# A change to a kernel

A Trainium2 kernel in raw Bass. Each change is traced through the code before it is run; then its result is given, and at the end why.

## The inputs

From the reference program:

~~~python
D_MODEL = 1024
BATCH = 1
SEQ = 512
DEPTH = 2
DEC_BATCH = 1
DEC_SEQ = 32
PAST_LEN = 512
CHUNK = 64
N_RET_HEADS = 4
RET_DK = 128
RET_DV = 256
RET_ROPE_THETA = 10000.0
N_DIFF_HEADS = 8
DIFF_HD = 64
DIFF_ROT = DIFF_HD // 4
ROPE_THETA = 500000.0
Q_BLOCK = 128
D_FF = 2816
CONV_W = 3
EPS = 1e-6
RET_QK = N_RET_HEADS * RET_DK
RET_V = N_RET_HEADS * RET_DV
DIFF_W = N_DIFF_HEADS * 2 * DIFF_HD
SPLITS = (RET_QK, RET_QK, RET_V, RET_V, DIFF_W, DIFF_W, DIFF_W, D_MODEL, D_MODEL)
IN_W = sum(SPLITS)
kernel_name = 'hybrid_retention_diffattn_streaming_step'
_drawn_inputs = setup_inputs
def setup_inputs(seed: int = 0) -> dict:
    key = jax.random.key(seed)
    ks = jax.random.split(key, 24)
    def nrm(k, shape, scale):
        return jax.random.normal(k, shape, jnp.float32) * scale
    return {
        'x_prompt': nrm(ks[0], (BATCH, SEQ, D_MODEL), 1.0),
        'x_sample': nrm(ks[1], (DEC_BATCH, DEC_SEQ, D_MODEL), 1.0),
        'cache_k': nrm(ks[2], (DEPTH, DEC_BATCH, PAST_LEN, N_DIFF_HEADS, 2 * DIFF_HD), 1.0),
        'cache_v': nrm(ks[3], (DEPTH, DEC_BATCH, PAST_LEN, N_DIFF_HEADS, 2 * DIFF_HD), 1.0),
        'state_ret': nrm(ks[4], (DEPTH, DEC_BATCH, N_RET_HEADS, RET_DK, RET_DV), 0.5),
        'state_conv': nrm(ks[5], (DEPTH, DEC_BATCH, CONV_W - 1, 2 * D_FF), 1.0),
        'norm1_g': 1.0 + nrm(ks[6], (DEPTH, D_MODEL), 0.05),
        'w_in': nrm(ks[7], (DEPTH, D_MODEL, IN_W), D_MODEL ** -0.5),
        'ret_norm_g': 1.0 + nrm(ks[8], (DEPTH, RET_DV), 0.05),
        'q_norm_g': 1.0 + nrm(ks[9], (DEPTH, DIFF_HD), 0.05),
        'k_norm_g': 1.0 + nrm(ks[10], (DEPTH, DIFF_HD), 0.05),
        'lambda_q1': nrm(ks[11], (DEPTH, DIFF_HD), 0.1),
        'lambda_k1': nrm(ks[12], (DEPTH, DIFF_HD), 0.1),
        'lambda_q2': nrm(ks[13], (DEPTH, DIFF_HD), 0.1),
        'lambda_k2': nrm(ks[14], (DEPTH, DIFF_HD), 0.1),
        'diff_norm_g': 1.0 + nrm(ks[15], (DEPTH, 2 * DIFF_HD), 0.05),
        'w_branch_a': nrm(ks[16], (DEPTH, RET_V, D_MODEL), RET_V ** -0.5),
        'w_branch_b': nrm(ks[17], (DEPTH, DIFF_W, D_MODEL), DIFF_W ** -0.5),
        'w_out': nrm(ks[18], (DEPTH, D_MODEL, D_MODEL), D_MODEL ** -0.5),
        'norm2_g': 1.0 + nrm(ks[19], (DEPTH, D_MODEL), 0.05),
        'w_up': nrm(ks[20], (DEPTH, D_MODEL, 2 * D_FF), D_MODEL ** -0.5),
        'conv_w': nrm(ks[21], (DEPTH, CONV_W, 2 * D_FF), CONV_W ** -0.5),
        'conv_b': nrm(ks[22], (DEPTH, 2 * D_FF), 0.02),
        'w_down': nrm(ks[23], (DEPTH, D_FF, D_MODEL), D_FF ** -0.5),
    }
def setup_inputs(seed=0):
    import zlib
    import numpy as np
    out = dict(_drawn_inputs(seed))
    spreads = {}
    factors = {'conv_b': 2.787}
    for name, (base, spread) in spreads.items():
        noise = np.random.default_rng([zlib.crc32(name.encode()), seed]).standard_normal(out[name].shape)
        drawn = base * np.exp(spread * noise) if base else spread * noise
        out[name] = __import__('jax').numpy.asarray(drawn.astype(out[name].dtype))
    for name, factor in factors.items():
        out[name] = (out[name] * factor).astype(out[name].dtype)
    return out
~~~

## The kernel

This version passes the check below. Parts that the changes do not touch are left out, as marked.

~~~python
from contextlib import ExitStack, contextmanager
import numpy as np
import concourse.bass as bass
from concourse import mybir
F32 = mybir.dt.float32
F32R = mybir.dt.float32r
ALU = mybir.AluOpType
ACT = mybir.ActivationFunctionType
AX = mybir.AxisListType.X
ds = bass.ds
P = 128
DEPTH = 2
D_MODEL = 1024
SEQ = 512
DEC = 32
PAST = 512
TOK = SEQ + DEC
HALF = TOK // 2
NT = SEQ // P
TILES = NT + 1
# ... lines 21 to 27 left out
KC = D_MODEL // P
UC = 256
# ... lines 30 to 32 left out
FB = FT // 2
# ... lines 34 to 62 left out
        np.eye(P, dtype=f), rc.reshape(P, -1), rs.reshape(P, -1), dc.reshape(P, -1), dsn.reshape(P, -1),
# ... lines 64 to 86 left out
        self.phase = "P"
# ... lines 88 to 95 left out
        self.layer, self.phase, self.index, self.here, self.waited = None, "end", None, {}, {}
# ... lines 97 to 99 left out
        self.phase, self.here, self.last, self.waited = phase, {}, None, {}
# ... lines 101 to 116 left out
    def at(self, sem, key=None, k=None):
        if k is None:
            k = self.known.keys[(self.phase, sem, key)] if self.known else 1
        k = max(k, self.waited.get(sem, k))
        if sem in self.pending and k > self.waited[sem]:
            self.settle()
        self.waited[sem] = k
        self.pending.add(sem)
        if self.known is None:
            return self.handles(sem), 1
        c = self.known
        if self.phase == "P":
            return self.handles(sem), k
        value = c.per.get("P", {}).get(sem, 0) + k
        if self.phase == "end":
            return self.handles(sem), value + DEPTH * c.layer(sem)
        value += c.start(self.phase).get(sem, 0)
        if c.layer(sem):
            value = self.layer * c.layer(sem) + value
        each = c.per.get(self.phase, {}).get(sem, 0)
        if self.index is not None and each:
            value = self.index * each + value
        return self.handles(sem), value
    def own(self):
        sem, k = self.last or (self.step, self.here.get(self.step, 0))
        return self.at(sem, k=k)
    def up(self, sem, key=None, n=1):
        self.pending.clear()
        self.here[sem] = self.here.get(sem, 0) + n
        if key is not None:
            assert (self.phase, sem, key) not in self.seen.keys, (self.phase, sem, key)
            self.seen.keys[(self.phase, sem, key)] = self.here[sem]
        if n == 1:
            self.last = (sem, self.here[sem])
        return self.handles(sem), n
# ... lines 152 to 159 left out
def program(nc, A, known):
# ... lines 161 to 163 left out
    with ctx:
# ... lines 165 to 171 left out
        acc = sb("acc", [P, TOK])
# ... lines 173 to 182 left out
        hl1 = sb("hl1", [P, KC, 2, TOK], F32R)
        xs = sb("xs", [P, KC, 2, DEC], F32R)
# ... lines 185 to 189 left out
        at = 0
# ... lines 191 to 213 left out
        rstd = sb("rstd", [P, 60])
        ssr = sb("ssr", [P, TILES, RET_HEADS])
        rest = sb("rest", [DEC, UC])
# ... lines 217 to 222 left out
        rawq = sb("rawq", [P, TILES, UC], F32, base)
        rk = rawq
        with ExitStack() as s:
            qz = sb("qz", [P, 2, 2 * TOK], F32, s)
            kdT = sb("kdT", [P, 2, TOK], F32, s)
            vd = sb("vd", [P, TILES, UC], F32, s)
            rawk = sb("rawk", [P, TILES, UC], F32, s)
# ... lines 230 to 238 left out
            sums = sb("sums", [P, 2, 2], F32, s)
# ... lines 240 to 250 left out
        with ExitStack() as s:
# ... lines 252 to 254 left out
            hl2 = sb("hl2", [P, KC, 2, TOK], F32R, s)
# ... lines 256 to 258 left out
            up = sb("up", [P, 2, 2, GP + 2], F32, s)
# ... lines 260 to 264 left out
        ps = ctx.enter_context(nc.psum_tensor("ps", [P, 4096], F32))
# ... lines 266 to 272 stand in the diff
            return ps[0:rows, BANK[bank] + off:BANK[bank] + off + n]
        UNITS = dict(S=1, D=4, R=11, M=16, F=FB + KC, G=FB + KC)
        FIRST = dict(S=0, D=1, R=17, M=28, F=44, G=55)
        LEN = dict(S=[UNIT], D=[UNIT] * 4, R=[UNIT] * 11, M=[UNIT] * 16, F=[UNIT] * FB + [DU] * KC, G=[UNIT] * FB + [DU] * KC)
# ... lines 277 to 290 left out
        def column(l, v):
            return vecs[:, ds(l, 1), v:v + 1].rearrange("p a b -> p (a b)")
        NORM2, RET_G, NEXT_NORM1 = KC, 2 * KC, 2 * KC + 3
        CUT = [(c, None) for c in range(KC - 1)] + [(KC - 1, 0), (KC - 1, 1)]
# ... lines 295 to 305 left out
        def sync_program(S):
# ... lines 307 to 368 left out
            e.wait_ge(*S.at("kv_out", k=0))
# ... lines 370 to 372 left out
            e.wait_ge(*S.at("w_ready", k=0))
        def pool_program(S):
            e = S.e
            def lo(phase, j):
                n = prep_len(phase, j)
                s = slot(phase, j)
# ... lines 379 to 384 stand in the diff
                e.tensor_tensor(rstd[:, at:at + n], ms[:, at:at + n], mhalf[:, at:at + n], ALU.pow).then_inc(
                    *S.up("pool_step", ("rstd", key)))
            def norm_power(bank):
                e.wait_ge(*S.at(f"dve_free_{bank}", "mean"))
                e.tensor_tensor(rs1[:, :], ms5[:, :], mhalf[:, 0:TILES], ALU.pow).then_inc(*S.up("rs_ready", "rstd"))
            S.prime("w_ready", 2)
            S.prime("pool_step", 1)
            e.memset(mhalf[:, :], -0.5).then_inc(*S.up("pool_step"))
            e.memset(one[:, :], 1.0).then_inc(*S.up("pool_step", "one"))
            lo("P", 0)
            with S.layers() as l:
                with S.body("S"):
# ... lines 397 to 399 left out
                    e.memset(rawq[:, NT, :], 0.0).then_inc(*S.up("pool_step", "zeroed"))
                    e.memset(rawk[:, NT, :], 0.0).then_inc(*S.up("pool_step"))
                    e.memset(odif[:, NT, :], 0.0).then_inc(*S.up("pool_step"))
                    e.memset(nmax[:, :, :], 0.0).then_inc(*S.up("pool_step"))
                    e.wait_ge(*S.own())
                    S.settle()
                    e.memset(qz[DIFF_HD:P, :, 0:TOK], 0.0).then_inc(*S.up("pool_step"))
                    e.wait_ge(*S.own())
# ... lines 408 to 414 stand in the diff
                    lo("D", 2)
                    power(20, "k")
                    lo("D", 3)
                    lo("D", 4)
                with S.body("R"):
                    for j in range(1, UNITS["R"] + 1):
                        lo("R", j)
                        if j % 3 == 2:
                            h = j // 3
                            e.wait_ge(*S.at("dve_step", ("ms", "ret", h)))
                            e.tensor_tensor(rsr[:, :], msr[:, :], mhalf[:, 0:TILES], ALU.pow).then_inc(*S.up("pool_step", ("rstd", "ret", h)))
# ... lines 426 to 440 left out
        def pe_program(S):
# ... lines 442 to 455 left out
            def mm_bank():
                tile[0] += 1
                return f"mm{(tile[0] - 1) % 2}"
# ... lines 459 to 464 left out
            def t_tile(j, col, half, X, act=0, dve=0, bank=None, chunk=None, last=None):
# ... lines 466 to 469 left out
                for c in range(KC):
                    w0 = c * UC + col * P
                    hi, lo = (X[:, c, v, half * HALF:(half + 1) * HALF] for v in (0, 1))
                    wh, wl = whi[:, s, w0:w0 + P], wlo[:, s, w0:w0 + P]
                    if chunk:
                        chunk(c, half)
                    e.matmul(out, wh, hi, start=(c == 0), stop=False)
                    e.matmul(out, wh, lo, start=False, stop=False)
                    ins = e.matmul(out, wl, hi, start=False, stop=(c == KC - 1))
                keys = [("T", j, col, half)] + ([("end", j)] if (col and half if last is None else last) else [])
# ... lines 480 to 486 stand in the diff
                ins.then_inc(*S.up("st_ready", "stats"))
            def spread(bank, other):
                acquire(other)
                acquire(bank, dve=1)
                e.wait_ge(*S.at("rs_ready", "rstd" if S.phase == "F" else None, None if S.phase == "F" else 0))
                for m in range(TILES):
                    r = ROWS[m]
# ... lines 494 to 501 stand in the diff
                    for c in range(KC):
                        hi, lo = (X[:, c, v, m * P:(m + 1) * P] for v in (0, 1))
                        wh, wl = (w[:, slot(S.phase, j), c * UC:(c + 1) * UC] for w in (whi, wlo))
                        if chunk:
                            chunk(c, int(m > 1))
                        e.matmul(out, hi, wh, start=(c == 0), stop=False)
                        e.matmul(out, hi, wl, start=False, stop=False)
                        ins = e.matmul(out, lo, wh, start=False, stop=(c == KC - 1))
                    ready(ins, ("N", j, m))
                else:
                    out = pv(bank, 2 * DEC, UC)
                    for c in range(KC):
                        st = XS[:, c, :, :].rearrange("p v s -> p (v s)")
# ... lines 515 to 527 stand in the diff
                        after(m)
# ... lines 529 to 535 left out
            S.prime("o_ready", 1)
            S.prime("t_ready", 1)
            S.prime("s_ready", 1)
            e.wait_ge(*S.at("pool_step", "one"))
# ... lines 540 to 549 stand in the diff
                            out = pv(S_BANKS[m], P, UC)
                            hi, lo = (hl1[:, c, v, m * P:(m + 1) * P] for v in (0, 1))
                            wh, wl = (w[:, 0, c * UC:(c + 1) * UC] for w in (whi, wlo))
                            e.matmul(out, hi, wh, start=(c == 0), stop=False)
                            e.matmul(out, hi, wl, start=False, stop=False)
# ... lines 555 to 560 stand in the diff
                        st = xs[:, c, :, :].rearrange("p v s -> p (v s)")
# ... lines 562 to 572 stand in the diff
                        for c in range(NT):
                            ins = e.transpose(pv("t", P, P, c * P), kc_n[:, c, :], ident)
                        ins.then_inc(*S.up("t_ready", ("kc", hh)))
                    def queries(m):
                        if m == 1:
                            e.wait_ge(*S.at("tables", k=0))
# ... lines 579 to 585 stand in the diff
                        for kind, t, c in FILL[filled[0]:filled[0] + n]:
                            u = 2 if kind == "g" else 3
                            if (t, c) == (0, 0) and kind != "s":
                                e.wait_ge(*S.at("w_ready", k=u))
# ... lines 590 to 593 left out
                            if kind == "g":
                                out = pv(bank, P, HALF)
                                w0 = c * UC + (t // 2) * P
                                hi, lo = (hl1[:, c, v, (t % 2) * HALF:(t % 2 + 1) * HALF] for v in (0, 1))
# ... lines 598 to 602 left out
                            elif kind == "q":
                                out = pv(bank, P, UC)
                                hi, lo = (hl1[:, c, v, t * P:(t + 1) * P] for v in (0, 1))
# ... lines 606 to 649 left out
                    def weighted(n):
# ... lines 651 to 657 left out
                        else:
# ... lines 659 to 663 left out
                            ins.then_inc(*S.up("t_ready", ("a", n)))
                    def values(n):
                        hh, ib = steps[n]
                        acquire("o", act=1)
# ... lines 668 to 688 stand in the diff
                            scores(n + 2)
                        fill(FILL_SHARE[n])
# ... lines 691 to 761 left out
                with S.body("M"):
                    start()
                    tile[0] = 0
                    def t_unit(j, X, act=0, dve=0, before=None, chunk=None):
                        e.wait_ge(*S.at("w_ready", k=j))
                        for t in range(4):
                            if before:
                                before(t)
                            t_tile(j, t // 2, t % 2, X, act, dve, bank=M_BANKS[t], chunk=chunk)
                    def ret_chunk(c):
                        if c == 0:
                            e.wait_ge(*S.at("act_step", k=0))
                        feature_transposes(lambda m: oret[0:ROWS[m], c, m, :], f"s{c % 2}", ("ret", c), 1, 1)
# ... lines 775 to 788 stand in the diff
                        if c == KC - 2:
                            e.wait_ge(*S.at("dve_free_s0", ("lo", "dif", KC - 2)))
                        if c == KC - 1:
                            e.wait_ge(*S.at("dve_free_s1", ("lo", "dif", KC - 1)))
                    for u in range(4):
                        t_unit(8 + u, hl1, dve=1, chunk=dif_ready if u == 0 else None)
                    def merged(c, half):
                        if c == 0:
                            e.wait_ge(*S.at("dve_step", ("lo", "mer", 10, 3)))
# ... lines 798 to 801 left out
                def feed_forward(phase):
                    start()
                    for j in range(FB):
                        e.wait_ge(*S.at("w_ready", k=j))
                        for t in range(4):
                            t_tile(j, 1 - t // 2, t % 2, hl1, dve=1 + t % 2, bank=UP_BANKS[j % 2][t], last=(t == 3),
                                   chunk=half_ready if phase == "F" and j == 0 and t < 2 else None)
# ... lines 809 to 818 left out
                    def down(u, half, k0, k1):
# ... lines 820 to 825 left out
                        for k in range(k0, k1):
                            wh, wl = (w[:, s, k * P:(k + 1) * P] for w in (whi, wlo))
                            hi, lo = (act[:, k, v, a:a + width] for v in (0, 1))
# ... lines 829 to 848 left out
                with S.body("G"):
                    feed_forward("G")
        SOFF = [0, 512, 896, 1152]
# ... lines 852 to 863 stand in the diff
            e = S.e
            def hi(phase, j, part):
                n = prep_len(phase, j)
                s = slot(phase, j)
                if part == 0:
                    if phase != "P":
                        if j >= 2:
                            e.wait_ge(*S.at("mm_ready", ("end", j - 2)))
                        else:
                            e.wait_ge(*S.at("mm_ready", k=0))
                    if phase != "P":
                        e.wait_ge(*S.at(f"raw{s}", k=32 * (j // 2 + 1)))
                if phase == "P":
                    e.wait_ge(*S.at(f"first{part}", "in"))
                a, b = (0, n // 2) if part == 0 else (n // 2, n)
                e.activation(whi[:, s, a:b], raw[:, s, a:b], ACT.Copy).then_inc(*S.up("hi_ready", ("hi", j, part)))
# ... lines 880 to 889 left out
            def norm_hi(c, part, g):
                h = span(part)
                S.settle()
                e.activation(hl1[:, c, 0, h], x[:, c, h], ACT.Copy, scale=g).then_inc(*S.up("h_hi", ("hi", c, part)))
            def norm_square(c, part):
                h = span(part)
                if c == 0:
                    e.wait_ge(*S.at("st_ready", k=0))
                if c > 2:
                    e.wait_ge(*S.at("acc_ready", ("acc", c - 2)))
                e.activation(acc[:, h] if c == 0 else sq[:, c % 2, h], x[:, c, h], ACT.Square).then_inc(
                    *S.up("sq_ready", ("sq", c, part)))
            def norm_chunk(c, part, g):
                norm_hi(c, part, g)
                norm_square(c, part)
# ... lines 905 to 921 left out
            e.wait_ge(*S.at("pool_step", "one"))
            e.activation(hr[:, 0:1], one[:, :], ACT.Square).then_inc(*S.up("act_step"))
            e.wait_ge(*S.at("gains", "in"))
# ... lines 925 to 934 stand in the diff
            e.activation(aT[:, 0, 0:2 * DEPTH], aT[:, 0, 8:8 + 2 * DEPTH], ACT.Exp).then_inc(*S.up("act_step", key="lexp"))
            with S.layers() as l:
# ... lines 937 to 942 stand in the diff
                        e.activation(rawq[:, m, :], pv(S_BANKS[m], P, UC), ACT.Copy, scale=rs1[:, m:m + 1]).then_inc(
                            *S.up(f"act_free_{S_BANKS[m]}", ("q", m)))
                    rest_copy(S_BANKS[NT], ("N", 0, NT), None)
                with S.body("D") as p:
                    def square(buf, name):
                        e.wait_ge(*S.own())
# ... lines 949 to 964 stand in the diff
                            if m < NT:
                                e.wait_ge(*S.at("mm_ready", ("N", u, m)))
                                e.activation(buf[:, m, :], pv(bank, P, UC), ACT.Copy, scale=rs1[:, m:m + 1]).then_inc(
                                    *S.up(f"act_free_{bank}", (name, m)))
# ... lines 969 to 976 stand in the diff
                                e.wait_ge(*S.at("pool_step", k=0))
# ... lines 978 to 983 left out
                    e.wait_ge(*S.at("t_ready", ("kc", 0)))
                    e.activation(kcT[:, :], pv("t", P, PAST), ACT.Copy).then_inc(*S.up("act_free_t", ("kc", 0)))
                    cache_load(S, e, l, p, 1, "k")
# ... lines 987 to 993 stand in the diff
                                e.activation(mer[:, ds(p * 2 + tt // 2, 1), (tt % 2) * HALF:(tt % 2 + 1) * HALF].rearrange("p a b -> p (a b)"),
                                             pv(bank, P, HALF), ACT.Copy).then_inc(*S.up(f"act_free_{bank}", ("ga", tt)))
                                if tt == 3:
# ... lines 997 to 1003 stand in the diff
                                e.activation(rawq[:, tt, :], pv(bank, P, UC), ACT.Copy, scale=rs1[:, tt:tt + 1]).then_inc(
                                    *S.up(f"act_free_{bank}", ("q'", tt)))
                            else:
                                rest_copy("mm0", ("N", 3, NT), prev)
# ... lines 1008 to 1057 left out
                    exps(0)
# ... lines 1059 to 1065 stand in the diff
                        if n == 6:
                            e.wait_ge(*S.at("t_ready", ("kc", 1)))
# ... lines 1068 to 1229 left out
                def feed_forward(phase):
# ... lines 1231 to 1288 left out
                    hi(phase, FB + 1, 1)
# ... lines 1290 to 1296 stand in the diff
                        if phase == "G":
                            next_norm(u - 1, None)
                        if u == 2:
                            e.wait_ge(*S.at("dve_free_o", "cs"))
# ... lines 1301 to 1323 left out
        def dve_program(S):
# ... lines 1325 to 1329 left out
            def norm_mean(bank):
                e.wait_ge(*S.at("st_ready", "stats"))
                e.wait_ge(*S.own())
                e.tensor_scalar(ms5[:, 0:NT], pv(bank, P, NT), 1.0 / D_MODEL, EPS, ALU.mult, ALU.add).then_inc(
                    *S.up(f"dve_free_{bank}"))
                e.tensor_scalar(ms5[0:2 * DEC, NT:TILES], pv(bank, 2 * DEC, 1, NT), 1.0 / D_MODEL, EPS, ALU.mult, ALU.add).then_inc(
                    *S.up(f"dve_free_{bank}", "mean"))
# ... lines 1337 to 1341 left out
            def norm_lo(c, part, g):
# ... lines 1343 to 1345 left out
                e.scalar_tensor_tensor(out=hl1[:, c, 1, h], in0=x[:, c, h], scalar=g, in1=hl1[:, c, 0, h].bitcast(F32),
                                       op0=ALU.mult, op1=ALU.subtract).then_inc(*S.up("h_lo", ("lo", c, part)))
            def norm_sum(c, part):
# ... lines 1349 to 1361 stand in the diff
            for b in BANK:
# ... lines 1363 to 1366 left out
            e.memset(ssr[:, :, :], 1.0).then_inc(*S.up("dve_step", key="ones"))
# ... lines 1368 to 1376 stand in the diff
                e.wait_ge(*S.own())
                e.tensor_tensor(v[:, 0:2, :], v[:, 0:2, :], v[:, 2:4, :], ALU.mult).then_inc(*S.up("dve_step"))
# ... lines 1379 to 1389 left out
                e.tensor_tensor(lam[:, l:l + 1], lam[:, l:l + 1], lamc[:, l:l + 1], ALU.subtract).then_inc(*S.up("dve_step"))
# ... lines 1391 to 1393 left out
                e.tensor_copy(sgn[DEC:2 * DEC, l:l + 1], lam[0:DEC, l:l + 1]).then_inc(*S.up("dve_step"))
            for l in range(DEPTH):
                e.wait_ge(*S.own())
                e.tensor_tensor(gd[:, l:l + 1], vecs[:, l, 18:19], lamc[:, 2 + l:3 + l], ALU.mult).then_inc(*S.up("dve_step"))
            with S.layers() as l:
                def sample_sum(buf, bank, key, *name):
                    e.wait_ge(*S.at(f"act_free_{bank}", ("rest",) + key))
                    e.wait_ge(*S.own())
# ... lines 1402 to 1408 stand in the diff
                    sample_sum(rawq[0:DEC, NT, :], S_BANKS[NT], ("N", 0, NT), "q")
                with S.body("D") as p:
                    lreg = l
                    e.wait_ge(*S.at("pool_step", k=0))
# ... lines 1413 to 1418 left out
                    def qk_apply(buf, name, v, between=None):
                        e.wait_ge(*S.at("pool_step", ("rstd", name)))
                        b3 = buf[:, :, :].rearrange("p m (h d) -> p (m h) d", d=DIFF_HD)
                        e.wait_ge(*S.own())
                        e.tensor_tensor(b3, b3, rstd[:, 0:20].unsqueeze(2).broadcast_to([P, 20, DIFF_HD]), ALU.mult).then_inc(
                            *S.up("dve_step"))
                        e.wait_ge(*S.own())
                        e.tensor_tensor(b3, b3, qkg[:, ds(lreg, 1), v, :].broadcast_to([P, 20, DIFF_HD]), ALU.mult).then_inc(
                            *S.up("dve_step"))
                        if between:
                            between()
                        b4 = buf[:, :, :].rearrange("p m (h d) -> p m h d", d=DIFF_HD)
                        x1, x2 = b4[:, :, :, 0:8], b4[:, :, :, 8:16]
                        c, s = (t.unsqueeze(2).broadcast_to([P, TILES, 4, 8]) for t in (dcos, dsin))
                        t1, t2 = (rt[:, k, :].rearrange("p (m h d) -> p m h d", m=TILES, h=4) for k in (0, 1))
                        e.wait_ge(*S.own())
                        e.tensor_tensor(t1, x2, s, ALU.mult).then_inc(*S.up("dve_step"))
                        e.wait_ge(*S.own())
                        e.tensor_tensor(t2, x1, s, ALU.mult).then_inc(*S.up("dve_step"))
                        e.wait_ge(*S.own())
                        e.tensor_tensor(x1, x1, c, ALU.mult).then_inc(*S.up("dve_step"))
                        e.wait_ge(*S.own())
                        e.tensor_tensor(x2, x2, c, ALU.mult).then_inc(*S.up("dve_step"))
                        e.wait_ge(*S.own())
                        e.tensor_tensor(x1, x1, t1, ALU.subtract).then_inc(*S.up("dve_step"))
# ... lines 1444 to 1451 stand in the diff
# ... lines 1452 to 1455 left out
# ... lines 1456 to 1462 stand in the diff
                        b = n % 2
# ... lines 1464 to 1527 left out
                with S.body("R"):
                    for hh in range(RET_HEADS):
# ... lines 1530 to 1547 left out
                        e.tensor_tensor(t1, x2, s, ALU.mult).then_inc(*S.up("dve_step"))
                        e.wait_ge(*S.own())
                        e.tensor_tensor(t2, x1, s, ALU.mult).then_inc(*S.up("dve_step"))
                        e.wait_ge(*S.own())
                        e.tensor_tensor(x1, x1, c, ALU.mult).then_inc(*S.up("dve_step"))
                        e.wait_ge(*S.own())
                        e.tensor_tensor(x2, x2, c, ALU.mult).then_inc(*S.up("dve_step"))
                        e.wait_ge(*S.own())
                        e.tensor_tensor(x1, x1, t1, ALU.subtract).then_inc(*S.up("dve_step"))
                        e.wait_ge(*S.own())
                        e.tensor_tensor(x2, x2, t2, ALU.add).then_inc(*S.up("dve_step", key=("rope", hh)))
# ... lines 1559 to 1602 left out
                        e.tensor_tensor(sTs_x[:, :], pv("s0", DEC, DEC), decay[0:DEC, hh % 2, 0:DEC], ALU.mult).then_inc(
                            *S.up("dve_free_s0", ("sTs", hh)))
# ... lines 1605 to 1627 left out
                        e.tensor_scalar(msr[:, :], ssr[:, :, head], 1.0 / RET_DV, EPS,
                                        ALU.mult, ALU.add).then_inc(*S.up("dve_step", key=("ms", "ret", hh)))
                        e.wait_ge(*S.at("pool_step", ("rstd", "ret", hh)))
                        e.tensor_tensor(rsr[:, :], rsr[:, :], rs1[:, :], ALU.mult).then_inc(*S.up("dve_step", key=("rsr", hh)))
                with S.body("M"):
                    e.wait_ge(*S.at("act_free_o", k=0))
                    e.wait_ge(*S.at("act_free_t", k=0))
                    def sums_of_dif(q):
                        e.wait_ge(*S.at("act_step", ("sqd", q)))
                        e.wait_ge(*S.own())
# ... lines 1638 to 1646 stand in the diff
                            e.wait_ge(*S.own())
                            e.tensor_tensor(v, v, rs, ALU.mult).then_inc(
                                *S.up("dve_step", key=("odif", q) if m == NT else None))
# ... lines 1650 to 1679 left out
                    for j in (2, 3):
                        for t in range(4):
                            ret_lo(4 * (j - 2) + t)
# ... lines 1683 to 1690 stand in the diff
                            bank = M_BANKS[t]
                            c, h0 = 2 * u + t // 2, (t % 2) * HALF
                            if t % 2:
                                e.wait_ge(*S.at(f"act_free_s{c % 2}", ("dif", c)))
                                e.wait_ge(*S.own())
                                e.scalar_tensor_tensor(out=hl1[:, c, 1, :], in0=pv(f"s{c % 2}", P, TOK), scalar=gd[:, ds(l, 1)],
                                                       in1=hl1[:, c, 0, :].bitcast(F32), op0=ALU.mult, op1=ALU.subtract).then_inc(
# ... lines 1698 to 1701 left out
                            e.wait_ge(*S.own())
# ... lines 1703 to 1710 stand in the diff
                            bank = M_BANKS[t]
# ... lines 1712 to 1724 left out
                            e.scalar_tensor_tensor(out=hl2[:, c, 1, h0:h0 + HALF], in0=mer[:, c, h0:h0 + HALF], scalar=0.5, in1=hl2[:, c, 0, h0:h0 + HALF].bitcast(F32), op0=ALU.mult, op1=ALU.subtract).then_inc(
                                *S.up("dve_step", key=("lo", "mer", j, t)))
                    for n in range(2 * KC):
                        u, t = n // 4, n % 4
                        v = x[:, n // 2, (n % 2) * HALF:(n % 2 + 1) * HALF]
# ... lines 1730 to 1736 stand in the diff
                        k = f * FB + j + s * FT
                        return conv[:, ds(l, 1), v, k:k + 1]
                    def evict(j, s, half):
                        bank = UP_BANKS[j % 2][2 * (1 - s) + half]
                        e.wait_ge(*S.at("mm_ready", ("T", j, s, half)))
# ... lines 1742 to 1799 left out
                    for n in range(2 * KC):
# ... lines 1801 to 1806 left out
                        else:
                            v = x[:, c, HALF:SEQ]
                            e.tensor_tensor(v, v, pv(bank, P, SEQ - HALF), ALU.add).then_inc(*S.up(f"dve_free_{bank}"))
# ... lines 1810 to 1816 stand in the diff
                            e.wait_ge(*S.own())
                            e.tensor_copy(csT[:, :, :].rearrange("p a b -> p (a b)"), pv("o", 2 * FB, 4 * P)).then_inc(
                                *S.up("dve_free_o", "cs"))
# ... lines 1820 to 1905 left out
~~~

## The check

Each version is built for the chip and then run in the instruction-level simulator with its race detector on. The run must end, and the outputs must be finite and agree with the reference within bounds. A version can fail by a data race, a semaphore race, a deadlock, NaN or inf, wrong values, a read of memory that it has not written, or a refusal by the build. The simulator fills memory that was never written with NaN and refuses most reads of bytes that still belong to an earlier tile. The race detector takes semaphore waits and drains, with what follows from them, as order. Queue order serves between TensorE's matmuls and transposes, except in the row-tile case below; on another engine it does not order a compute instruction's write after an earlier compute instruction's read, whatever the distance. It also counts as data races, when nothing orders them, two engines on one PSUM bank and 32-partition quadrant, reads included; two matmuls from different row tiles of one tiling mode into one bank and quadrant; and two Pool instructions in which different Q7 cores both read or both write the same 16 partitions, the cores being counted from each operand's start partition. A wait on an engine's compute instruction covers its earlier compute instructions. Most reads of SBUF or PSUM bytes last written under another tensor's name are refused, padding included.

## Change 1, to the kernel above

~~~diff
--- before.py
+++ after.py
@@ -266,7 +266,7 @@
         BANK = dict(mm0=0, mm1=512, s0=1024, s0b=1536, s1=2048, s1b=2560, t=3072, o=3584)
         UP_BANKS = (("s0", "s1", "s0b", "s1b"), ("mm0", "mm1", "t", "o"))
         M_BANKS = ("mm0", "mm1", "t", "o")
-        S_BANKS = ("t", "o", "s0", "s1", "s0b")
+        S_BANKS = ("o", "s0", "s1", "s0b", "s1b")
         def down_bank(n):
             return ("mm0", "mm1", "t")[(n + 2) % 3]
         def pv(bank, rows, n, off=0):
@@ -379,6 +379,8 @@
                 for part, (a, b) in enumerate(((0, n // 2), (n // 2, n))):
                     e.wait_ge(*S.at("hi_ready", ("hi", j, part) if phase == "P" else None, None if phase == "P" else 2 * j - 1 + part))
                     ins = e.tensor_tensor(wlo[:, s, a:b], raw[:, s, a:b], whi[:, s, a:b].bitcast(F32), ALU.subtract)
+                    if part == 0 and (phase, j) in (("P", 0), ("G", UNITS["G"])):
+                        ins.then_inc(*S.up("w_half"))
                 ins.then_inc(*S.up("w_ready", ("lo", j)))
             def power(n, key, at=0):
                 e.wait_ge(*S.at("dve_step", ("ms", key)))
@@ -408,7 +410,7 @@
                     S.settle()
                     e.memset(qz[0:DIFF_HD, :, TOK:2 * TOK], 0.0).then_inc(*S.up("pool_step"))
                     lo("S", 1)
-                    norm_power("s1b")
+                    norm_power("t")
                 with S.body("D") as p:
                     lo("D", 1)
                     power(20, "q")
@@ -480,7 +482,10 @@
                 ready(ins, *keys)
             def stats(bank):
                 acquire(bank, dve=2)
-                e.wait_ge(*S.at("acc_ready", k=0))
+                if S.phase == "S":
+                    e.wait_ge(*S.at("acc_ready", ("acc", KC - 1)))
+                else:
+                    e.wait_ge(*S.at("acc_ready", k=0))
                 blocks = [(m, m * P, (m + 1) * P) for m in range(NT)] + [(NT, SEQ - DEC, TOK), (NT, SEQ, TOK)]
                 for m, a, b in blocks:
                     ins = e.matmul(pv(bank, b - a, 1, m), acc[:, a:b], one[:, :], start=True, stop=True)
@@ -494,8 +499,8 @@
                     ins = e.matmul(pv(bank, P, r, m * P), rs1[0:r, m:m + 1].broadcast_to([r, P]), ident[0:r, 0:r],
                                    start=True, stop=True)
                 ins.then_inc(*S.up("s_ready", "spread"))
-            def n_tile(j, m, X, XS, act=0, dve=0, chunk=None):
-                bank = mm_bank()
+            def n_tile(j, m, X, XS, act=0, dve=0, chunk=None, bank=None):
+                bank = bank or mm_bank()
                 acquire(bank, act, dve)
                 if m < NT:
                     out = pv(bank, P, UC)
@@ -515,13 +520,13 @@
                         e.matmul(out, st, whi[:, slot(S.phase, j), c * UC:(c + 1) * UC], start=(c == 0), stop=False)
                         ins = e.matmul(out, st, wlo[:, slot(S.phase, j), c * UC:(c + 1) * UC], start=False, stop=(c == KC - 1))
                     ready(ins, ("N", j, m), ("end", j))
-            def n_unit(j, X, XS, dve=False, before=None, after=None, chunk=None):
+            def n_unit(j, X, XS, dve=False, before=None, after=None, chunk=None, last_bank=None):
                 e.wait_ge(*S.at("w_ready", k=j))
                 for m in range(TILES):
                     if before:
                         before(m)
                     if m == NT:
-                        n_tile(j, m, X, XS, act=1, dve=1)
+                        n_tile(j, m, X, XS, act=1, dve=1, bank=last_bank)
                     else:
                         n_tile(j, m, X, XS, act=int(not dve), dve=int(dve), chunk=chunk if m in (0, 2) else None)
                     if after:
@@ -540,10 +545,12 @@
             with S.layers():
                 with S.body("S"):
                     start()
-                    e.wait_ge(*S.at("w_ready", k=0))
+                    e.wait_ge(*S.at("w_half", k=0))
                     for m in range(TILES):
                         acquire(S_BANKS[m], act=1, dve=int(m == NT))
                     for c in range(KC):
+                        if c == KC // 2:
+                            e.wait_ge(*S.at("w_ready", k=0))
                         for m in range(NT):
                             if m in (0, 2):
                                 half_ready(c, m // 2)
@@ -555,6 +562,8 @@
                             ins = e.matmul(out, lo, wh, start=False, stop=(c == KC - 1))
                             if c == KC - 1:
                                 ready(ins, ("N", 0, m))
+                        if c == KC - 2:
+                            stats("t")
                     e.wait_ge(*S.at("xs_ready", k=0))
                     out = pv(S_BANKS[NT], 2 * DEC, UC)
                     for c in range(KC):
@@ -562,11 +571,10 @@
                         e.matmul(out, st, whi[:, 0, c * UC:(c + 1) * UC], start=(c == 0), stop=False)
                         ins = e.matmul(out, st, wlo[:, 0, c * UC:(c + 1) * UC], start=False, stop=(c == KC - 1))
                     ready(ins, ("N", 0, NT), ("end", 0))
-                    stats("s1b")
                 with S.body("D"):
                     start()
                     tile[0] = 0
-                    n_unit(0, hl1, xs)
+                    n_unit(0, hl1, xs, last_bank="o")
                     def cached_keys(hh):
                         e.wait_ge(*S.at(f"cache_k{hh}", "in"))
                         acquire("t", act=1)
@@ -579,7 +587,7 @@
                             e.wait_ge(*S.at("dve_step", ("rope", "q")))
                             for hh in range(2):
                                 feature_transposes(lambda m: rawq[0:ROWS[m], m, hh * P:(hh + 1) * P], f"s{hh}", ("q", hh), 1, 2)
-                    n_unit(1, hl1, xs, after=queries)
+                    n_unit(1, hl1, xs, after=queries, last_bank="o")
                     cached_keys(0)
                     filled = [0, None]
                     def fill(n):
@@ -668,21 +676,23 @@
                         if ib < NT:
                             e.wait_ge(*S.at("act_free_t", ("aT", n)))
                             if n == 0:
-                                e.wait_ge(*S.at("act_free_mm0", ("v", 3)))
-                                e.wait_ge(*S.at("act_free_mm1", ("v", 2)))
+                                e.wait_ge(*S.at("act_free_mm1", ("v", 3)))
+                                e.wait_ge(*S.at("act_free_mm0", ("v", 2)))
                             for jb in range(ib + 1):
                                 ins = e.matmul(pv("o", P, HW), aT[:, n % 2, jb * P:(jb + 1) * P],
                                                vd[:, jb, hh * HW:(hh + 1) * HW], start=(jb == 0), stop=(jb == ib))
                         else:
                             e.wait_ge(*S.at("dve_free_t", ("aT", n)))
-                            e.wait_ge(*S.at("dve_free_mm1", ("rest", "v")))
+                            e.wait_ge(*S.at("dve_free_o", ("rest", "v")))
                             e.wait_ge(*S.at(f"cache_v{hh}", "in"))
                             for c in range(TILES):
                                 r = ROWS[c]
                                 v = vc_n[:, c, :] if c < NT else vd[0:DEC, NT, hh * HW:(hh + 1) * HW]
                                 ins = e.matmul(pv("o", DEC, HW), aTs[0:r, c, :], v, start=(c == 0), stop=(c == NT))
                         ins.then_inc(*S.up("o_ready", (hh, ib)))
+                    fill(FILL_MID)
                     scores(0)
+                    fill(FILL_MID)
                     scores(1)
                     for n in range(10):
                         if n + 2 < 10:
@@ -775,14 +785,20 @@
                     spread("s0", "s0b")
                     for j in range(4):
                         t_unit(j, hl1, dve=1, before=(lambda t, j=j: ret_chunk(4 * (j - 2) + t)) if j >= 2 else None)
-                    e.wait_ge(*S.at("dve_free_s0", ("lo", "ret", KC - 2)))
-                    e.wait_ge(*S.at("dve_free_s1", ("lo", "ret", KC - 1)))
+                    def ret_ready(c, half):
+                        if c == 0:
+                            e.wait_ge(*S.at("dve_free_s1", ("lo", "ret", KC - 3)))
+                        if c == KC - 2:
+                            e.wait_ge(*S.at("dve_free_s0", ("lo", "ret", KC - 2)))
+                        if c == KC - 1:
+                            e.wait_ge(*S.at("dve_free_s1", ("lo", "ret", KC - 1)))
                     def dif_chunk(c):
                         if c in (0, 4):
                             e.wait_ge(*S.at("dve_step", ("odif", c // 4)))
                         feature_transposes(lambda m: odif[0:ROWS[m], m, c * P:(c + 1) * P], f"s{c % 2}", ("dif", c), 1, 1)
                     for u in range(4):
-                        t_unit(4 + u, hl2, dve=1, before=lambda t, u=u: dif_chunk(2 * u + t // 2) if t % 2 else None)
+                        t_unit(4 + u, hl2, dve=1, before=lambda t, u=u: dif_chunk(2 * u + t // 2) if t % 2 else None,
+                               chunk=ret_ready if u == 0 else None)
                     def dif_ready(c, half):
                         if c == 0:
                             e.wait_ge(*S.at("dve_free_s1", ("lo", "dif", KC - 3)))
@@ -852,12 +868,13 @@
         FILL = ([("g", t, c) for t in range(4) for c in range(KC)] + [("q", t, c) for t in range(NT) for c in range(KC)]
                 + [("s", 0, c) for c in range(KC)])
         FILL_FIRST = 16
-        FILL_SHARE = (5, 5, 5, 5, 5, 5, 5, 5, 5, 5)
+        FILL_MID = 2
+        FILL_SHARE = (5, 5, 5, 4, 4, 5, 5, 5, 4, 4)
         FILL_DONE = {}
         for end in range(KC, len(FILL) + 1, KC):
             kind, t, _ = FILL[end - 1]
             FILL_DONE[(kind, t)] = ([-1] if end <= FILL_FIRST else []) + [
-                n for n in range(10) if FILL_FIRST + sum(FILL_SHARE[:n + 1]) >= end] + [10]
+                n for n in range(10) if FILL_FIRST + 2 * FILL_MID + sum(FILL_SHARE[:n + 1]) >= end] + [10]
         def filled_at(n):
             return [tile for tile, at in FILL_DONE.items() if at[0] == n]
         def act_program(S):
@@ -925,10 +942,8 @@
             for c, part in CUT:
                 e.wait_ge(*S.at(f"x_in{c}", "x"))
                 norm_hi(c, part, vecs[:, 0, c:c + 1])
-                if c in (2, 4):
-                    hi("P", 0, c // 2 - 1)
-            for c, part in CUT:
-                norm_square(c, part)
+                if c in (1, 3):
+                    hi("P", 0, c // 2)
             sample_copies()
             e.wait_ge(*S.at("params", "in"))
             e.wait_ge(*S.at("dve_step", "lamp"))
@@ -937,6 +952,9 @@
                 with S.body("S"):
                     hi("S", 1, 0)
                     hi("S", 1, 1)
+                    for c, part in CUT:
+                        e.wait_ge(*S.at("h_lo", k=0 if part else c - KC))
+                        norm_square(c, part)
                     e.wait_ge(*S.at("rs_ready", "rstd"))
                     for m in range(NT):
                         e.wait_ge(*S.at("mm_ready", ("N", 0, m)))
@@ -949,16 +967,13 @@
                         e.activation(prob[:, :, :].rearrange("p a b -> p (a b)")[:, 0:TILES * UC],
                                      buf[:, :, :].rearrange("p a b -> p (a b)"), ACT.Square).then_inc(
                                          *S.up("act_step", key=("sq", name)))
-                    for s in ("dve_step", "dve_free_o", "kv_out", "o_ready", "t_ready", "dve_free_mm0", "dve_free_s0b",
+                    for s in ("dve_step", "dve_free_o", "kv_out", "o_ready", "t_ready", "dve_free_mm0", "dve_free_s1b",
                               "act_free_mm0", "act_free_mm1", "act_free_t", "act_free_o", "act_free_s0", "act_free_s1"):
                         e.wait_ge(*S.at(s, k=0))
-                    square(rawq, "q")
                     prev = None
-                    t = 0
                     for u, (name, buf) in enumerate((("k", rawk), ("v", vd))):
                         for m in range(TILES):
-                            bank = f"mm{t % 2}"
-                            t += 1
+                            bank = f"mm{m % 2}" if m < NT else "o"
                             if m == 0:
                                 hi("D", u + 1, 0)
                                 hi("D", u + 1, 1)
@@ -969,8 +984,10 @@
                             else:
                                 rest_copy(bank, ("N", u, m), prev)
                                 prev = (f"dve_free_{bank}", ("rest", name))
+                            if u == 0 and m == 0:
+                                square(rawq, "q")
                             if u == 1 and m == 0:
-                                e.wait_ge(*S.at("dve_free_mm0", ("rest", "k")))
+                                e.wait_ge(*S.at("dve_free_o", ("rest", "k")))
                                 e.wait_ge(*S.at("dve_step", ("ss", "q")))
                                 square(rawk, "k")
                             if u == 1 and m == 2:
@@ -987,7 +1004,7 @@
                     def take_filled(n):
                         for kind, tt in filled_at(n):
                             if kind == "g":
-                                bank = f"mm{(10 + tt) % 2}"
+                                bank = f"mm{tt % 2}"
                                 e.wait_ge(*S.at("mm_ready", ("T", 2, tt // 2, tt % 2)))
                                 e.wait_ge(*S.own())
                                 S.settle()
@@ -997,7 +1014,7 @@
                                     hi("D", 4, 0)
                                     hi("D", 4, 1)
                             elif kind == "q":
-                                bank = f"mm{(14 + tt) % 2}"
+                                bank = f"mm{tt % 2}"
                                 e.wait_ge(*S.at("mm_ready", ("N", 3, tt)))
                                 if tt == 0:
                                     e.wait_ge(*S.at("s_ready", ("q", 1)))
@@ -1059,7 +1076,7 @@
                     e.wait_ge(*S.at("dve_step", ("rope", "k")))
                     kv_store(S, e, l, p, "k", rawk)
                     exps(1)
-                    e.wait_ge(*S.at("dve_free_mm1", ("rest", "v")))
+                    e.wait_ge(*S.at("dve_free_o", ("rest", "v")))
                     e.wait_ge(*S.own())
                     kv_store(S, e, l, p, "v", vd)
                     for n in range(10):
@@ -1290,7 +1307,7 @@
                     def next_norm(c, part):
                         n = 2 * c + (1 if part is None else part)
                         e.wait_ge(*S.at(f"dve_free_{down_bank(n)}", ("x", n)))
-                        norm_chunk(c, part, column(l, NEXT_NORM1 + c))
+                        norm_hi(c, part, column(l, NEXT_NORM1 + c))
                     for u in range(1, KC):
                         hi(phase, FB + u + 1, 0)
                         hi(phase, FB + u + 1, 1)
@@ -1349,13 +1366,14 @@
                 e.wait_ge(*S.at("sq_ready", ("sq", c, part)))
                 e.wait_ge(*S.own())
                 e.tensor_tensor(acc[:, :], acc[:, :], sq[:, c % 2, :], ALU.add).then_inc(*S.up("acc_ready", ("acc", c)))
-            def norm_behind(n, g):
+            def norm_behind(n, g, sums):
                 if n == 2 * KC - 1:
                     norm_lo(KC - 1, 1, g(KC - 1))
-                    norm_sum(KC - 1, 1)
+                    if sums:
+                        norm_sum(KC - 1, 1)
                 elif n >= 2 and n % 2 == 0:
                     norm_lo(n // 2 - 1, None, g(n // 2 - 1))
-                    if n > 2:
+                    if n > 2 and sums:
                         norm_sum(n // 2 - 1, None)
                     if n == 2 * KC - 2:
                         norm_lo(KC - 1, 0, g(KC - 1))
@@ -1368,9 +1386,6 @@
             e.wait_ge(*S.at("gains", "in"))
             for c, part in CUT:
                 norm_lo(c, part, vecs[:, 0, c:c + 1])
-            for c, part in CUT:
-                if c and part != 0:
-                    norm_sum(c, part)
             e.wait_ge(*S.at("lambdas", "in"))
             for l in range(DEPTH):
                 v = prob[:, l, 0:4 * DIFF_HD].rearrange("p (a b) -> p a b", a=4)
@@ -1402,7 +1417,10 @@
                     e.scalar_tensor_tensor(out=buf, in0=pv(bank, DEC, UC), scalar=rs1[0:DEC, NT:TILES], in1=rest[:, 0:UC],
                                            op0=ALU.mult, op1=ALU.add).then_inc(*S.up(f"dve_free_{bank}", ("rest",) + name))
                 with S.body("S"):
-                    norm_mean("s1b")
+                    for c, part in CUT:
+                        if c and part != 0:
+                            norm_sum(c, part)
+                    norm_mean("t")
                     e.wait_ge(*S.at("rs_ready", "rstd"))
                     e.tensor_scalar(hr[:, :], rs1[:, :], 0.5, None, ALU.mult).then_inc(*S.up("dve_step"))
                     e.wait_ge(*S.at("pool_step", "zeroed"))
@@ -1444,8 +1462,7 @@
                         e.wait_ge(*S.own())
                         e.tensor_tensor(x2, x2, t2, ALU.add).then_inc(*S.up("dve_step", key=("rope", name)))
                     qk_sums("q")
-                    qk_apply(rawq, "q", 0)
-                    sample_sum(rawk[0:DEC, NT, :], "mm0", ("N", 0, 4), "k")
+                    qk_apply(rawq, "q", 0, lambda: sample_sum(rawk[0:DEC, NT, :], "o", ("N", 0, 4), "k"))
                     qk_sums("k")
                     for hh in range(2):
                         e.wait_ge(*S.at("s_ready", ("q", hh)))
@@ -1456,7 +1473,7 @@
                         e.tensor_scalar(qz[DIFF_HD:P, hh, TOK:TOK + DEC], ps[DIFF_HD:P, BANK[f"s{hh}"] + SEQ:BANK[f"s{hh}"] + TOK], DIFF_HD ** -0.5, None, ALU.mult).then_inc(
                             *S.up(f"dve_free_s{hh}", key=("q1", hh)))
                     qk_apply(rawk, "k", 1)
-                    sample_sum(vd[0:DEC, NT, :], "mm1", ("N", 1, 4), "v")
+                    sample_sum(vd[0:DEC, NT, :], "o", ("N", 1, 4), "v")
                     steps = [(hh, ib) for hh in range(2) for ib in range(TILES)]
                     def maxes(n):
                         hh, ib = steps[n]
@@ -1638,9 +1655,10 @@
                         e.tensor_reduce(ss[:, q * 20:q * 20 + 20], squares_of_dif[:, :, :].rearrange("p m (h d) -> p (m h) d", h=4), AX, ALU.add).then_inc(
                             *S.up("dve_step", key=("ssd", q)))
                         mean(20, HW, f"dif{q}", q * 20)
-                    def scale_dif(q):
-                        e.wait_ge(*S.at("pool_step", ("rstd", f"dif{q}")))
-                        for m in range(TILES):
+                    def scale_dif(q, m0, m1):
+                        if m0 == 0:
+                            e.wait_ge(*S.at("pool_step", ("rstd", f"dif{q}")))
+                        for m in range(m0, m1):
                             r = ROWS[m]
                             v = odif[0:r, m, q * 512:(q + 1) * 512].rearrange("p (h d) -> p h d", h=4)
                             rs = rstd[0:r, q * 20 + m * 4:q * 20 + m * 4 + 4].unsqueeze(2).broadcast_to([r, 4, HW])
@@ -1683,8 +1701,12 @@
                             raw_gate(j, t)
                             if t % 2:
                                 kept_gate(2 * j + t // 2)
-                            if j == 3 and t == 0:
-                                scale_dif(0)
+                            if j == 2:
+                                scale_dif(0, t, t + 1)
+                            elif t == 0:
+                                scale_dif(0, NT, TILES)
+                            else:
+                                scale_dif(1, t - 1, t)
                     for u in range(4):
                         j = 4 + u
                         for t in range(4):
@@ -1703,8 +1725,8 @@
                             e.scalar_tensor_tensor(out=mer[:, c, h0:h0 + HALF], in0=mer[:, c, h0:h0 + HALF], scalar=1.0,
                                                    in1=pv(bank, P, HALF), op0=ALU.add, op1=ALU.mult).then_inc(
                                 *S.up(f"dve_free_{bank}", ("wa", u, t)))
-                            if u == 0 and t == 3:
-                                scale_dif(1)
+                            if u == 0 and t in (1, 3):
+                                scale_dif(1, 3 + t // 2, 4 + t // 2)
                     for u in range(4):
                         j = 8 + u
                         for t in range(4):
@@ -1730,7 +1752,7 @@
                         e.wait_ge(*S.at("mm_ready", ("T", 12 + u, t // 2, t % 2)))
                         e.wait_ge(*S.own())
                         e.tensor_tensor(v, v, pv(M_BANKS[t], P, HALF), ALU.add).then_inc(*S.up(f"dve_free_{M_BANKS[t]}", ("x", u, t)))
-                        norm_behind(n, lambda c: column(l, NORM2 + c))
+                        norm_behind(n, lambda c: column(l, NORM2 + c), True)
                 def feed_forward(phase):
                     f = GROUP[phase]
                     def w(v, j, s):
@@ -1810,7 +1832,7 @@
                             v = x[:, c, SEQ:TOK]
                             e.tensor_tensor(v, v, pv(bank, P, DEC, SEQ + 2 - HALF), ALU.add).then_inc(*S.up(f"dve_free_{bank}", ("x", n)))
                         if phase == "G":
-                            norm_behind(n, lambda c: column(l, NEXT_NORM1 + c))
+                            norm_behind(n, lambda c: column(l, NEXT_NORM1 + c), False)
                         if n == 2:
                             e.wait_ge(*S.at("o_ready", "cs"))
                             e.wait_ge(*S.at("cs_out", k=0))
~~~

### Trace

1. The hunks in order.
- `S_BANKS` becomes o, s0, s1, s0b, s1b.
- Pool `lo` raises a new `w_half` for (P,0) and (G,last). `norm_power` moves to "t".
- `stats` in S waits for ("acc", KC-1).
- `n_tile`/`n_unit` take a bank. S waits `w_half`, then `w_ready` at c=4, and `stats("t")` moves inside the loop.
- D sends the sample tiles of units 0 and 1 to "o".
- `values` has renamed waits, and `fill(FILL_MID)` goes before scores 0 and 1.
- M's `ret_ready` is a chunk callback.
- `FILL_SHARE` and `FILL_DONE` change.
- Act: P's hi order; the squares move from P and G into S; D's `square(rawq)` comes later; banks are renamed; `next_norm` does only `norm_hi`.
- DVE: sums move into S; `sample_sum` k goes inside `qk_apply`; `scale_dif` is split.

2. `w_half`: is the count right? P raises it once and each layer's G once, through `("G", UNITS["G"])`. PE waits with k=0 in S, which gives 1 + layer·1: layer 0 needs 1, layer 1 needs 2. Only Pool raises it. Coverage: n is KC·UC = 2048, part 0 is 0..1023, which is c=0..3 at `c * UC`. PE waits `w_ready` at `c == KC // 2` = 4. whi part 0 is covered because Pool waited `hi_ready` for that part first. P's `if c in (1, 3): hi("P", 0, c // 2)` gives parts 0 and 1. Closed.

3. Squares in S: is x complete? `e.wait_ge(*S.at("h_lo", k=0 if part else c - KC))`. A phase of `norm_lo` raises h_lo nine times, in the order c=0..6, (7,0), (7,1). With nine before S, c=0 waits for 9-8=1, c=6 for 7, (7,0) for 8, (7,1) for 9. In G, `norm_behind` does lo(6) then lo(7,0) at n=14 and lo(7,1) at n=15, the same order. Each lo follows the adds into its x chunk on DVE, and the semaphore covers those earlier instructions. For layer 0 Act itself waited `x_in`.

4. Reuse of acc and sq. At c=0 Act waits `st_ready` k=0, so the last stats, which read acc, are done. Those stats had waited for all of `acc_ready`, so the old readers of both sq slots are done when c=1 and c=2 write. From c=3 the wait is ("acc", c-2): c=7 needs acc 5, which used sq[1]. DVE's loop `if c and part != 0` sums c=1..6 and (7,1), seven sums. PE's ("acc", 7) is the seventh, inside phase S, and the key is no longer raised in P or G (`sums` False). M passes True, and `stats` in other phases keeps k=0. Where sq lies is left out, so its neighbours in memory cannot be settled from the printed lines.

5. Can S deadlock? PE after c=6 stops at stats until acc 7. DVE begins S with these sums and needs only `sq_ready`. Act needs hi("S",1), whose mm wait is k=0, and earlier h_lo. None of these needs PE's c=7. Then st_ready → `norm_mean("t")`, two `dve_free_t`, matching `acquire(bank, dve=2)` → Pool `norm_power("t")` → `rs_ready` → Act copies. PE goes on meanwhile to c=7. The chain is acyclic. Bank t is not in the new `S_BANKS`, so stats and the open accumulation groups share no bank, as the Trainium skill's page on PSUM requires when a first matmul clears its bank's bits.

6. D's start: `square(rawq)` reads copies freed on o, s0, s1, s0b, but the wait list names no `act_free_s0b`. Is the m=3 copy unordered? The list has `dve_free_s1b`. The DVE `sample_sum` behind it waited for Act's rest copy on s1b, which is later on Act than the s0b copy, so a wait on it covers that copy. In addition `square` now follows the first rawk copy and waits `S.own()`. Ordered both ways.

7. Bank o in D. PE unit 0: m=0..3 on mm0, mm1, mm0, mm1, m=4 on o. Unit 1 is the same, since a given bank does not advance `tile[0]`. Act uses `f"mm{m % 2}" if m < NT else "o"`. Fills then start at tile 8: g tt → mm{tt%2}, q at 12 → mm{tt%2}, s at 16 → mm0, which agrees with `rest_copy("mm0", ...)`. `values(0)` waits act_free_mm1 ("v",3) and mm0 ("v",2): right parities.

8. Cycle through o? PE unit 1 m=4 needs ("rest","k"). DVE does that inside `qk_apply(rawq)` after the second multiply, needing Pool's rstd q, which needs Act's square after unit 0 m=0, and Act's rest copy of (0,4). The queries at m=1 of unit 1 need rope q, later on DVE but dependent only on those. Act's u=1, m=0 waits ("rest","k") after its own rest copy. `rest` is refilled for v only after `prev` = ("rest","k"). For the first refill `dve_free_s1b` k=0 covers S's reader. `values(0)` acquires o after ("rest","v"), which DVE issues before any `maxes`. Within `qk_apply`, the following `S.own()` waits on dve_free_o, later than the multiplies, so the reads of rawq are covered. No cycle.

9. Fill: 16, then 2 and 2, then shares summing to 46, total 66 as before with 50. Tile 3 ends at 24: 20+5=25, so n=0, and `2 * FILL_MID` is counted. Tile 4 ends at 32: 20+15=35, n=2. The first mid fill opens g2 on mm0 and needs Act's ("ga",0). If Act took tiles marked -1 only after `exps(0)`, PE before scores(0) would hang. The printed lines from `exps(0)` to the n loop hold no such call, and the lines before `exps(0)` are left out; the -1 mark suggests a call before it, but this is not shown.

10. M: `ret_ready` at c=0 waits ("lo","ret",5), covering chunks 0..5 by DVE order, then 6 and 7 at their chunks. Tile t=0 runs all eight chunks before `dif_chunk(0)` at t=1, so later tiles are covered. `scale_dif`: j=2 gives m=0..3, j=3 t=0 gives m=4 for q=0. j=3 t=1..3 gives q=1 m=0..2, u=0 t=1 gives 3 and t=3 gives 4. Every m once; the key comes at m=NT; the rstd wait is at m0=0. PE's `dif_chunk` 0 and 4 wait those keys at units 4 and 6.

11. The earlier rstd waits: dif0 at j=2 t=0, dif1 at j=3 t=1. Pool's powers and the `sums_of_dif` calls are left out. `ret_lo` and the gate of each step precede the scaling, so PE's unit 3 can still go on while DVE waits. No visible cycle.

12. Weighing. No fault shows in the printed lines. The residual risk is a hang from the mid fill or from the earlier dif waits, both resting on hidden order. The riskiest new access is Act's square of x and write of acc in S, closed by `S.at("h_lo", k=0 if part else c - KC)` and the `st_ready` wait. The forecast is a pass.

Verdict before the run: it passes the check (chance of passing: 79 in 100).

### Result

The version passed the check.

## Why change 1 passed

A near version failed with a data race:

~~~text
RaceCondition: Single-core race (core 0)
READ(rawq) without proper synchronization with prior op WRITE(rawq) which is DVE instruction #37, but this READ is only synchronized with DVE instructions through #36.
[cut]
~~~

From that version to this one:

~~~diff
--- before.py
+++ after.py
@@ -968,5 +968,5 @@
                                      buf[:, :, :].rearrange("p a b -> p (a b)"), ACT.Square).then_inc(
                                          *S.up("act_step", key=("sq", name)))
-                    for s in ("dve_step", "dve_free_o", "kv_out", "o_ready", "t_ready", "dve_free_mm0", "dve_free_s0b",
+                    for s in ("dve_step", "dve_free_o", "kv_out", "o_ready", "t_ready", "dve_free_mm0", "dve_free_s1b",
                               "act_free_mm0", "act_free_mm1", "act_free_t", "act_free_o", "act_free_s0", "act_free_s1"):
                         e.wait_ge(*S.at(s, k=0))
~~~

The easiest place to break is the first square in D. `square(rawq, "q")` reads all of `rawq` on Act, including the sample rows that DVE writes with `sample_sum(rawq[0:DEC, NT, :], S_BANKS[NT], ...)`. That write raises `dve_free_{bank}`. With the new `S_BANKS` the last bank is "s1b", where it was "s0b", so the semaphore that marks the write has changed its name.

The passing version follows it: the list before the square holds "dve_free_s1b". The near version still held "dve_free_s0b", which that write no longer raises. Its message says the READ of `rawq` is ordered only through DVE #36 and misses the WRITE, #37. The pair is likely `sample_sum` as #37 and the `hr` scaling printed before it in S as #36: that scaling raises `dve_step`, which the list also waits for.

Moving the square behind the first `rawk` copy does not help, since `S.own()` waits on Act's own last increment, not on DVE's. The kernel before the change was protected by the same list, because its `S_BANKS[NT]` was "s0b" and the list named "dve_free_s0b".

The deciding rule is the race detector's, from the section on the check and the message: a cross-engine read needs a semaphore wait that covers the write.

On a chip. No chip run of this version is shown, and a pass in the simulator leaves that open.

The trace in hindsight. The forecast was right. Step 6 came nearest: it picked out `dve_free_s1b`, but used it for Act's copy on s0b; the DVE write of the sample rows in `rawq`, which the near version exposed, was not named. Step 8 used the same wait for `rest`. Step 12 called the square into `acc` the riskiest access, while the near run shows the square of `rawq` to be fragile.

One sentence is too broad: step 11 says that PE's unit 3 can go on while DVE waits. That holds for the dif1 wait at j=3 t=1. During the dif0 wait at j=2 t=0, DVE has not yet done `raw_gate(2, 1)` or the lo of ret chunk 1, so PE stops in unit 2, at the latest at `ret_chunk(3)`, which reuses bank s1. The other steps hold on the printed lines. The shares sum to 46, the total to 66, and the `scale_dif` trips cover each m once.

Step 4 (place of `sq`), step 9 (when -1 tiles are taken) and step 11 (Pool's powers) rested on left-out lines. The pass settles the hang doubts of steps 9 and 11 and shows no reported clash for `sq` in the simulator.

To carry over. When a change moves a tile to another PSUM bank and the semaphore's name is built from the bank, check every wait list that names the old bank, and for each reader of the evacuated SBUF buffer find the wait that covers its last writer.
